# A change to a kernel

A Trainium2 kernel in Tile for eight cores. Each change is traced through the code before it is run; then its result is given, and at the end why.

## The inputs

From the reference program:

~~~python
D_MODEL = 1024
BATCH = 1
SEQ = 1024
DEPTH = 1
MIX_WIDTH = D_MODEL
GLA_WIDTH = MIX_WIDTH // 2
GLA_HEADS = 4
GLA_DV = GLA_WIDTH // GLA_HEADS
GLA_DK = GLA_DV // 2
GLA_GATE_RANK = 16
GLA_GATE_NORMALIZER = 16.0
GLA_CHUNK = 64
SB_WIDTH = MIX_WIDTH - GLA_WIDTH
SB_HEAD_DIM = 64
SB_HEADS = SB_WIDTH // SB_HEAD_DIM
SB_BLOCK = 128
MEM_LEN = 256
MEM_HEADS = 4
MEM_HEAD_DIM = D_MODEL // MEM_HEADS
D_FF = -(-8 * D_MODEL // (3 * 256)) * 256
RMS_EPS = 1e-6
GLA_QK_W = GLA_HEADS * GLA_DK
GLA_V_W = GLA_HEADS * GLA_DV
IN_SIZES = (GLA_QK_W, GLA_QK_W, GLA_V_W, GLA_V_W, GLA_GATE_RANK, SB_WIDTH, SB_WIDTH, SB_WIDTH)
D_IN = sum(IN_SIZES)
kernel_name = "hybrid_gla_stickbreaking_memxattn_swiglu"
_drawn_inputs = setup_float32
def setup_float32(seed: int = 0) -> dict:
    key = jax.random.key(0)
    ks = jax.random.split(key, 24)
    f32 = jnp.float32
    def w(k, shape, fan_in):
        return jax.random.normal(k, (DEPTH,) + shape, f32) * (fan_in ** -0.5)
    def gain(k, n):
        return 1.0 + 0.01 * jax.random.normal(k, (DEPTH, n), f32)
    return {
        "x": jax.random.normal(ks[0], (BATCH, SEQ, D_MODEL), f32),
        "mem": jax.random.normal(ks[1], (BATCH, MEM_LEN, D_MODEL), f32),
        "mix_norm_w": gain(ks[2], D_MODEL),
        "w_in": w(ks[3], (D_MODEL, D_IN), D_MODEL),
        "w_gk_up": w(ks[4], (GLA_GATE_RANK, GLA_QK_W), GLA_GATE_RANK),
        "b_gk": 0.1 * jax.random.normal(ks[5], (DEPTH, GLA_QK_W), f32),
        "gla_norm_w": gain(ks[6], GLA_DV),
        "sb_norm_w": gain(ks[7], SB_HEAD_DIM),
        "w_out": w(ks[8], (MIX_WIDTH, D_MODEL), MIX_WIDTH),
        "xattn_norm_w": gain(ks[9], D_MODEL),
        "mem_norm_w": gain(ks[10], D_MODEL),
        "w_mq": w(ks[11], (D_MODEL, D_MODEL), D_MODEL),
        "w_mkv": w(ks[12], (D_MODEL, 2 * D_MODEL), D_MODEL),
        "mq_norm_w": gain(ks[13], MEM_HEAD_DIM),
        "mk_norm_w": gain(ks[14], MEM_HEAD_DIM),
        "w_mo": w(ks[15], (D_MODEL, D_MODEL), D_MODEL),
        "ffn_norm_w": gain(ks[16], D_MODEL),
        "w_gate_up": w(ks[17], (D_MODEL, 2 * D_FF), D_MODEL),
        "w_down": w(ks[18], (D_FF, D_MODEL), D_FF),
    }
def setup_float32(seed=0):
    import zlib
    import numpy as np
    out = dict(_drawn_inputs(seed))
    spreads = {}
    factors = {'mix_norm_w': 4.708,
     'b_gk': 3.433,
     'gla_norm_w': 8.0,
     'sb_norm_w': 8.0,
     'xattn_norm_w': 8.0,
     'mem_norm_w': 8.0,
     'mq_norm_w': 8.0,
     'mk_norm_w': 8.0,
     'ffn_norm_w': 8.0}
    for name, (base, spread) in spreads.items():
        noise = np.random.default_rng([zlib.crc32(name.encode()), seed]).standard_normal(out[name].shape)
        drawn = base * np.exp(spread * noise) if base else spread * noise
        out[name] = __import__('jax').numpy.asarray(drawn.astype(out[name].dtype))
    for name, factor in factors.items():
        out[name] = (out[name] * factor).astype(out[name].dtype)
    return out
def setup_inputs():
    return {k: jnp.asarray(v).astype(jnp.bfloat16) for k, v in setup_float32(0).items()}
~~~

## The kernel

This version passes the check below. Parts that the changes do not touch are left out, as marked.

~~~python
import contextlib
import numpy as np
import concourse.bass as bass
from concourse import mybir
G = [list(range(8))]
F32 = mybir.dt.float32
F16 = mybir.dt.float16
BF16 = mybir.dt.bfloat16
U16 = mybir.dt.uint16
ACT = mybir.ActivationFunctionType
ALU = mybir.AluOpType
X = mybir.AxisListType.X
EPS = 1e-6
CH = ("core_a", "core_b", "hbm")
LEVELS = (64, 32, 16, 8, 4, 2, 1)
I_ONES, I_PRE, I_SUF, I_ID, I_NEG = 7, 8, 9, 10, 11
def input_shard_spec():
    return {"w_mkv": (None, None, CH)}
def _constants():
# ... lines 20 to 33 left out
    ident = np.eye(128)
# ... lines 35 to 37 left out
    par = np.zeros((8, 128, 4), np.float32)
# ... lines 39 to 46 left out
def kernel(tc, ins, outs):
# ... lines 48 to 52 left out
    w_in = ins["w_in"][0]
    xin = ins["x"][0]
    MM = nc.tensor.matmul
    ET = mybir.EngineType
    with (
        tc.sbuf_pool(name="slots", bufs=6, reuse_waits="tile") as wp,
# ... lines 59 to 63 left out
    ):
        def big(name="big"):
            return pbig.tile([128, 1024], F32, name=name, tag="big")
        def small(dt=F32, n=512, p=128):
            return psml.tile([p, n], dt, name="small", tag="small")
        def pt8(dt=F16):
            return psml.tile([128, 8, 128], dt, name="small", tag="small")
# ... lines 71 to 73 left out
        cp = ea.enter_context(tc.sbuf_pool(name="sta", bufs=1))
        sa = ea.enter_context(tc.sbuf_pool(name="stb", bufs=2))
        xa = slot("xa")
        hT = slot("hT")
        def load_x(t):
            nc.sync.dma_start(out=xa[:, t, :], in_=xin[t * 128:(t + 1) * 128, :])
        cf = pp.tile([128, 12, 128], F16, name="cf")
# ... lines 81 to 89 stand in the diff
        nc.vector.memset(eps[:], EPS)
        dum = pp.tile([128, 1], F32, name="dum")
        wz = cp.tile([128, 512], BF16, name="wz")
        nc.vector.memset(wz[:], 0.5)
        ones_f = pp.tile([128, 128], F32, name="ones_f")
        nc.vector.memset(ones_f[:], 1.0)
        zeros = cp.tile([128, 1], F16, name="zeros")
        nc.vector.memset(zeros[:], 0.0)
        ones_b = pp.tile([128, 1], BF16, name="ones_b")
        nc.vector.memset(ones_b[:], 1.0)
        def preload(fn):
            nc.scalar.activation(dum[:], eps[:], fn)
        def warm(n):
            ps = small()
# ... lines 104 to 116 stand in the diff
        wB = rawf[:, 1024:2048].rearrange("p (k c) -> p k c", k=8)
        wV = rawf[:, 2048:3584].rearrange("p (k c) -> p k c", k=8)
        wG = rawf[:, 3584:4608].rearrange("p (k c) -> p k c", k=8)
        mem_sb = rawf[:, 4608:6656].rearrange("p (a d) -> p a d", a=2)
        wAf = cp.tile([128, 8, 128], F16, name="wAf")
        wBf = cp.tile([128, 8, 128], F16, name="wBf")
        wCf = cp.tile([128, 8, 320], F16, name="wCf")
        wGf = cp.tile([128, 8, 128], F16, name="wGf")
        def wcols(col, n):
            return w_in[:, bass.ds(col, n)].rearrange("(k p) c -> p k c", p=128)
        def bc8(t, n):
            return t[:].unsqueeze(2).to_broadcast([128, 8, n])
        def load_w(name, src):
            t = slot(name)
            v = src.rearrange("(k p) n -> p k n", p=128)
            for k in range(8):
                nc.sync.dma_start(out=t[:, k], in_=v[:, k])
# ... lines 134 to 143 stand in the diff
            load_x(t)
        nc.sync.dma_start(out=wV[:, :, 0:64], in_=wcols(pid * 64 + 2576, 64))
        nc.sync.dma_start(out=wV[:, :, 64:192], in_=wcols(hd * 2 + 512, 128))
        bgk = cp.tile([128, 64], BF16, name="bgk")
        nc.sync.dma_start(out=bgk[:], in_=ins["b_gk"][0, bass.ds(hd, 64)].partition_broadcast(128))
        nc.sync.dma_start(out=wG, in_=wcols(hd * 2 + 1024, 128))
        nc.sync.dma_start(out=mem_sb, in_=ins["mem"][0].rearrange("(a p) d -> p a d", p=128))
        pr = pp.tile([128, 4], F32, name="pr")
        nc.sync.dma_start(out=pr[:], in_=c_par[bass.ds(pid, 1)].rearrange("o p c -> (o p) c"))
# ... lines 153 to 157 left out
        sbw = pp.tile([128, 1], BF16, name="sbw")
        for b in range(2):
            nc.sync.dma_start(out=sbw[b * 64:b * 64 + 64, :], in_=ins["sb_norm_w"][0].rearrange("(p k) -> p k", k=1))
        wmkv = cp.tile([128, 8, 256], BF16, name="wmkv")
        nc.sync.dma_start(out=wmkv[:], in_=ins["w_mkv"][0].rearrange("(k p) c -> p k c", p=128))
        memw = col("memw", ins["mem_norm_w"][0], 8)
        nc.sync.dma_start(out=cf[:, 0:10, :], in_=cfv[:, 0:10, :])
        sel = cp.tile([128, 7, 128], U16, name="sel")
        nc.sync.dma_start(out=sel[:], in_=c_sel[:].rearrange("p (a b) -> p a b", a=7))
        mkw = col("mkw", ins["mk_norm_w"][0], 2)
        mqw = col("mqw", ins["mq_norm_w"][0], 2)
        xaw = col("xaw", ins["xattn_norm_w"][0], 8)
        ffw = col("ffw", ins["ffn_norm_w"][0], 8)
        xr = pp.tile([128, 1024], BF16, name="xr")
        nc.sync.dma_start(out=xr[0:64, :], in_=xin[bass.ds(pid * 64, 64), :])
# ... lines 173 to 198 stand in the diff
        qs = cp.tile([128, 1024], F16, name="qs")
        ks = cp.tile([128, 1024], F16, name="ks")
        tk = cp.tile([128, 8, 320], F16, name="tk")
        def sumsq(src, dst, act):
            junk = sp.tile([128, 1024], BF16, name="junk" if act else "junkv", bufs=1)
            if act:
                nc.scalar.activation(junk[:], src, ACT.Square, accum_out=dst)
            else:
                V_.scalar_tensor_tensor(out=junk[:], in0=src, scalar=1.0, in1=src, op0=ALU.mult, op1=ALU.mult, accum_out=dst)
        def tr8(dst, src, act):
            pt = pt8(BF16)
            for k in range(8):
                nc.tensor.transpose(pt[:, k, :], src[:, k * 128:(k + 1) * 128], idb[:])
            if act:
                nc.scalar.activation(dst, pt[:], ACT.Copy)
            else:
                V_.tensor_copy(dst, pt[:])
        def do_x(t, dve_ss):
            tr8(hT[:, :, t * 128:(t + 1) * 128], xa[:, t, :], dve_ss)
            sumsq(xa[:, t, :], ss[:, t:t + 1], not dve_ss)
        def mm_F(w, n):
            ps = small()
# ... lines 221 to 236 stand in the diff
        def xtr(t, act):
# ... lines 238 to 254 stand in the diff
            for c0 in range(0, S, 512):
                c1 = min(S, c0 + 512)
                MM(z[:, c0:c1], lhsT=qs[0:64, i * 128:(i + 1) * 128], rhs=ks[0:64, c0:c1], start=True, stop=c1 != S)
            MM(z[:, S - 128:S], lhsT=ident, rhs=neg, start=False, stop=True)
# ... lines 259 to 307 stand in the diff
        def load_gu(c, pool=wp):
            j0 = c * 4
            nj = min(4, 22 - j0)
            t = slot("wgu_t", (128, 8, 2, 512), pool=pool)
            for b in range(2):
                o = b * 2816 + j0 * 128
                for k in range(0, 8, 2):
                    nc.sync.dma_start(out=t[:, k:k + 2, b, 0:nj * 128], in_=wgu[:, k:k + 2, o:o + nj * 128])
            wgs[c] = t
        def load_dn(c, pool=wp):
            t = slot("wdn_t", pool=pool)
            for k in range(min(8, 22 - c * 8)):
                nc.sync.dma_start(out=t[:, k], in_=wdn[:, c * 8 + k, :])
            wd[c] = t
# ... lines 322 to 339 stand in the diff
            A = At[i]
# ... lines 341 to 356 stand in the diff
            for k in range(8):
                MM(ps[:, 0:320], lhsT=hT[:, k, i * 128:(i + 1) * 128], rhs=wCf[:, k, :], start=k == 0, stop=k == 7)
            pT_[i] = ps
        def ev_T(i):
            nc.scalar.activation(tk[:, i, :], pT_[i][:, 0:320], ACT.Copy, scale=RS[:, i:i + 1])
        uu = cp.tile([128, 8, 64], F32, name="uu")
        go = cp.tile([128, 512], F32, name="go")
        g = cp.tile([128, 8, 64], F16, name="g")
        gw = cp.tile([128, 4, 64], F16, name="gw")
        vw = cp.tile([128, 4, 128], F16, name="vw")
        own_v = bass.ds(par_v * 4, 4)
        mT = cp.tile([128, 2, 8, 128], BF16, name="mT")
        kvr = cp.tile([128, 2, 256], F32, name="kvr", tag="wmkvr")
# ... lines 370 to 376 stand in the diff
                for k in range(8):
                    MM(ps[:, 0:256], lhsT=mT[:, a, k, :], rhs=wmf[:, k, :], start=k == 0, stop=k == 7)
                kvps.append(ps)
        def mem_kv_ev():
# ... lines 381 to 427 stand in the diff
                for c in range(4):
                    cs = slice(q * 512 + c * 128, q * 512 + (c + 1) * 128)
# ... lines 430 to 463 stand in the diff
        def lev(ps, xk, xq, q, hh, c, j0, j1, i0, i1):
            sl = slice(hh * 64, hh * 64 + 64)
            o = c * 128
            MM(ps[j0:j1, o + i0:o + i1], lhsT=xk[sl, q, o + j0:o + j1], rhs=xq[sl, q, o + i0:o + i1], start=True, stop=True, skip_group_check=True)
        def level(xk, xq, q, hh):
            ps = small()
            for c in range(4):
                lev(ps, xk, xq, q, hh, c, 0, 128, 0, 128)
# ... lines 472 to 543 stand in the diff
        kn = cp.tile([128, 2, 256], F16, name="kn", tag="est")
        for a in range(2):
            V_.tensor_scalar(out=kn[:, a, :], in0=kvr[:, a, :], scalar1=rk[:, a:a + 1], scalar2=None, op0=ALU.mult)
        ptk = pt8()
# ... lines 548 to 574 stand in the diff
        V_.tensor_tensor(out=kT[:], in0=ptk[:, 0:4, :].rearrange("p (d a) m -> p d (a m)", d=2), in1=mkk[:].unsqueeze(2).to_broadcast([128, 2, 256]), op=ALU.mult)
# ... lines 576 to 582 stand in the diff
            cc.wait_inc(recv, inc, acquire=[kva[:]])
        ea.close()
        eb = contextlib.ExitStack()
        qp = eb.enter_context(tc.sbuf_pool(name="post", bufs=1, reuse_waits="tile"))
        lp = eb.enter_context(tc.sbuf_pool(name="late", bufs=2, reuse_waits="tile"))
        gte = qp.tile([1, 8], F16, name="gte")
        nc.sync.dma_start(out=gte[:], in_=ogr[0:1, 0, 0:8])
        load_gu(2)
        load_gu(3, lp)
# ... lines 592 to 599 left out
        def resid_T(ps, res, xo, w8, w8f, dst, mms, ss2):
            xh = qp.tile([128, 1024], F16, name="r_h", bufs=1)
            junk = qp.tile([128, 512], BF16, name="r_junk", bufs=1)
# ... lines 603 to 606 left out
            for n in range(2):
                pt = psml.tile([128, 4, 128], F16, name="small", tag="small")
# ... lines 609 to 619 left out
        def rstd2(ss2, name):
            st = qp.tile([128, 1], F32, name=name + "_t")
# ... lines 622 to 631 left out
        r1s = qp.tile([128, 1], F32, name="r1s")
        V_.tensor_scalar(out=r1s[:], in0=r1[:], scalar1=r1[:], scalar2=1.0 / 256, op0=ALU.mult, op1=ALU.mult)
# ... lines 634 to 644 left out
        psc = [small(), small()]
        pss = small()
        mx = qp.tile([128, 4], F32, name="mx")
        for hp in range(2):
            for h in range(2):
                for d in range(2):
                    MM(psc[hp][:, h * 256:(h + 1) * 256], lhsT=qT[:, (hp * 2 + h) * 2 + d, :], rhs=kva[:, hp * 2 + h, d, :], start=d == 0, stop=d == 1)
            V_.tensor_reduce(out=mx[:, hp * 2:hp * 2 + 2], in_=psc[hp][:].rearrange("p (h m) -> p h m", h=2), axis=X, op=ALU.max)
        for h in range(4):
# ... lines 654 to 663 stand in the diff
        pe = qp.tile([128, 4, 256], F16, name="pe")
        sm = qp.tile([128, 4], F32, name="sm")
        rs = qp.tile([128, 4], F32, name="rs")
        pT = qp.tile([128, 4, 2, 128], F16, name="pT")
        om = qp.tile([128, 8, 128], F16, name="om")
# ... lines 669 to 675 stand in the diff
                V_.tensor_scalar(out=pe[:, h, :], in0=pe[:, h, :], scalar1=rs[:, h:h + 1], scalar2=None, op0=ALU.mult)
            pt = psml.tile([128, 4, 128], F16, name="small", tag="small")
            for h in range(2):
                for a in range(2):
                    nc.tensor.transpose(pt[:, h * 2 + a, :], pe[:, hp * 2 + h, a * 128:(a + 1) * 128], ident)
            V_.tensor_copy(pT[:, hp * 2:hp * 2 + 2].rearrange("p h a t -> p (h a) t"), pt[:])
# ... lines 682 to 688 left out
        po2 = [small(), small()]
        for n in range(2):
            for c in range(4):
                MM(po2[n][:], lhsT=om[:, c, :], rhs=w_mo[:, c, n * 512:(n + 1) * 512], start=c == 0, stop=False)
        def mm_mo(n, ns):
            for c in range(4, 8):
                MM(po2[n][:], lhsT=om[:, c, :], rhs=w_mo[:, c, ns], start=False, stop=c == 7)
# ... lines 696 to 702 stand in the diff
        act = qp.tile([128, 22, 128], BF16, name="act")
        for j0 in range(0, 22, 4):
# ... lines 705 to 707 left out
            pg = [small(), small()]
# ... lines 709 to 725 left out
        for q, (c0, c1) in enumerate(pieces):
            ps = small()
# ... lines 728 to 733 left out
        with tc.collective(replica_groups=G, shared_outs=[yas[:]], sems=len(pieces)) as cc:
            def send(q):
                c0, c1 = pieces[q]
                return cc.remote_dma_broadcast_einops(yas[:, :, c0:c1], ys[q][:], remote_sem=cc.sems[q], repeat="R p f -> S p R f")
            incs = [send(0), send(1)]
            for q, (c0, c1) in enumerate(pieces):
                if q + 2 < len(pieces):
                    incs.append(send(q + 2))
                cc.wait_inc(cc.sems[q], incs[q], acquire=[yas[:, :, c0:c1]])
# ... lines 743 to 746 left out
~~~

## The check

Each version is built for the chip and then run in the instruction-level simulator with its race detector on. The run must end, and the outputs must be finite and agree with the reference within bounds. A version can fail by a data race, a semaphore race, a deadlock, NaN or inf, wrong values, a read of memory that it has not written, or a refusal by the build. The simulator fills memory that was never written with NaN and refuses most reads of bytes that still belong to an earlier tile. Tile gives a tile its slot at its first write; tiles of one tag take their slots in the order in which the code first writes them, while other ready work may be reordered; a deadlock over slots is found when the kernel is built. The race detector takes semaphore waits and drains, with what follows from them, as order. Queue order serves between TensorE's matmuls and transposes, except in the row-tile case below; on another engine it does not order a compute instruction's write after an earlier compute instruction's read, whatever the distance. It also counts as data races, when nothing orders them, two engines on one PSUM bank and 32-partition quadrant, reads included; two matmuls from different row tiles of one tiling mode into one bank and quadrant; and two Pool instructions in which different Q7 cores both read or both write the same 16 partitions, the cores being counted from each operand's start partition. A wait on an engine's compute instruction covers its earlier compute instructions. Most reads of SBUF or PSUM bytes last written under another tensor's name are refused, padding included.

## Change 1, to the kernel above

~~~diff
--- before.py
+++ after.py
@@ -81,9 +81,7 @@
         cfv = c_f[:].rearrange("p (a b) -> p a b", a=12)
         nc.scalar.dma_start(out=cf[:, 10:12, :], in_=cfv[:, 10:12, :])
         wn = cp.tile([128, 8], BF16, name="wn")
-        nc.scalar.dma_start(out=wn[:], in_=ins["mix_norm_w"][0].rearrange("(k p) -> p k", p=128))
         wgk = cp.tile([128, 8, 16], BF16, name="wgk")
-        nc.scalar.dma_start(out=wgk[:], in_=w_in[:, 1536:1552].rearrange("(k p) c -> p k c", p=128))
         ident = cf[:, I_ID, :]
         neg = cf[:, I_NEG, :]
         eps = pp.tile([128, 1], F32, name="eps")
@@ -104,13 +102,18 @@
             for _ in range(n):
                 MM(ps[:], lhsT=wz[:, 0:128], rhs=wz[:], start=True, stop=True)
         preload(ACT.Sqrt)
-        load_x(0)
-        load_x(1)
+        for t in range(4):
+            load_x(t)
+        nc.sync.dma_start(out=wn[:], in_=ins["mix_norm_w"][0].rearrange("(k p) -> p k", p=128))
         pid = nc.sync.partition_id()
         par = pid % 2
         hd = (pid // 2) * 64
         par_t = nc.tensor.partition_id() % 2
         par_v = nc.vector.partition_id() % 2
+        par_a = nc.scalar.partition_id() % 2
+        par_g = nc.gpsimd.partition_id() % 2
+        mhalf = pp.tile([128, 1], F32, name="mhalf")
+        nc.vector.memset(mhalf[:], -0.5)
         raw = slot("raw")
         rawf = raw[:].rearrange("p a b -> p (a b)")
         wA = rawf[:, 0:1024].rearrange("p (k c) -> p k c", k=8)
@@ -134,10 +137,9 @@
             return t
         nc.sync.dma_start(out=wA[:, :, 0:64], in_=wcols(pid * 64 + 1552, 64))
         nc.sync.dma_start(out=wA[:, :, 64:128], in_=wcols(hd, 64))
-        load_x(2)
-        load_x(3)
         nc.sync.dma_start(out=wB[:, :, 0:64], in_=wcols(pid * 64 + 2064, 64))
         nc.sync.dma_start(out=wB[:, :, 64:128], in_=wcols(hd + 256, 64))
+        nc.sync.dma_start(out=wgk[:], in_=w_in[:, 1536:1552].rearrange("(k p) c -> p k c", p=128))
         wup = cp.tile([16, 64], BF16, name="wup")
         nc.sync.dma_start(out=wup[:], in_=ins["w_gk_up"][0][:, bass.ds(hd, 64)])
         for t in range(4, 8):
@@ -173,26 +175,28 @@
         nc.sync.dma_start(out=xr[64:128, :], in_=xin[bass.ds(pid * 64 + 512, 64), :])
         w_out = load_w("w_out", ins["w_out"][0])
         G_, V_ = nc.gpsimd, nc.vector
-        G_.tensor_tensor(out=wAf[:, :, 0:64], in0=wA[:, :, 0:64], in1=bc8(wn, 64), op=ALU.mult)
         wn8 = cp.tile([128, 8], F32, name="wn8")
         V_.tensor_scalar(out=wn8[:], in0=wn[:], scalar1=0.125, scalar2=None, op0=ALU.mult)
+        G_.tensor_tensor(out=wAf[:, :, 0:64], in0=wA[:, :, 0:64], in1=bc8(wn, 64), op=ALU.mult)
         G_.tensor_tensor(out=wBf[:, :, 64:128], in0=wB[:, :, 64:128], in1=bc8(wn, 64), op=ALU.mult)
-        G_.tensor_copy(wCf[:, :, 64:128], wBf[:, :, 64:128])
-        G_.tensor_tensor(out=wCf[:, :, 0:64], in0=wV[:, :, 0:64], in1=bc8(wn, 64), op=ALU.mult)
-        G_.tensor_tensor(out=wCf[:, :, 128:256], in0=wV[:, :, 64:192], in1=bc8(wn, 128), op=ALU.mult)
-        G_.tensor_tensor(out=wGf[:], in0=wG, in1=bc8(wn, 128), op=ALU.mult)
         wmf = cp.tile([128, 8, 256], F16, name="wmf")
-        G_.tensor_tensor(out=wmf[:], in0=wmkv[:], in1=bc8(memw, 256), op=ALU.mult)
+        def fold_T():
+            G_.tensor_tensor(out=wCf[:, :, 128:256], in0=wV[:, :, 64:192], in1=bc8(wn, 128), op=ALU.mult)
+            G_.tensor_tensor(out=wGf[:], in0=wG, in1=bc8(wn, 128), op=ALU.mult)
+            G_.tensor_tensor(out=wmf[:], in0=wmkv[:], in1=bc8(memw, 256), op=ALU.mult)
+        Pt = [cp.tile([128, 1026], F16, name=f"P{b}") for b in range(2)]
+        for b in range(2):
+            V_.memset(Pt[b][:, 1025:1026], 1.0)
+        def pow_rs(out, t, n):
+            G_.tensor_tensor(out=out, in0=t, in1=mhalf[:].to_broadcast([128, n]), op=ALU.pow)
         def rstd_of(ss, n, inv, name, pool=sp):
             s = pool.tile([128, n], F32, name=name + "_s")
-            nc.scalar.activation(s[:], ss, ACT.Sqrt, bias=eps[:], scale=inv)
+            G_.tensor_scalar(out=s[:], in0=ss, scalar1=inv, scalar2=EPS, op0=ALU.mult, op1=ALU.add)
             r = pool.tile([128, n], F32, name=name + "_r")
-            nc.vector.reciprocal(r[:], s[:])
+            pow_rs(r[:], s[:], n)
             return r
         idb = cp.tile([128, 128], BF16, name="idb")
-        V_.tensor_copy(idb[:], ident)
         idf = pp.tile([128, 128], F32, name="idf")
-        V_.tensor_copy(idf[:], ident)
         ss = cp.tile([128, 8], F32, name="ss")
         RS = cp.tile([128, 8], F32, name="RS")
         RB = cp.tile([128, 1024], F32, name="RB")
@@ -221,16 +225,30 @@
             for k in range(8):
                 MM(ps[:, 0:512], lhsT=w[:, k, :], rhs=hT[:, k, n * 512:(n + 1) * 512], start=k == 0, stop=k == 7)
             return ps
-        def mk_RB(n):
+        def mk_rs(n):
+            r4 = RS[:, n * 4:n * 4 + 4]
             st = sp.tile([128, 4], F32, name="st4")
-            nc.scalar.activation(st[:], ss[:, n * 4:n * 4 + 4], ACT.Sqrt, bias=eps[:], scale=1.0 / 1024)
+            if n == 0:
+                nc.scalar.activation(st[:], ss[:, 0:4], ACT.Sqrt, bias=eps[:], scale=1.0 / 1024)
+                V_.reciprocal(r4, st[:])
+            else:
+                G_.tensor_scalar(out=st[:], in0=ss[:, 4:8], scalar1=1.0 / 1024, scalar2=EPS, op0=ALU.mult, op1=ALU.add)
+                pow_rs(r4, st[:], 4)
+        def mk_dg(n):
             r4 = RS[:, n * 4:n * 4 + 4]
-            V_.reciprocal(r4, st[:])
             dg = sp.tile([128, 4, 128], F32, name="dg", bufs=1, tag="junkv")
             V_.tensor_tensor(out=dg[:], in0=idf[:].unsqueeze(1).to_broadcast([128, 4, 128]), in1=r4.unsqueeze(2).to_broadcast([128, 4, 128]), op=ALU.mult)
+            return dg
+        def mm_RB(dg):
             ps = small()
             MM(ps[:, 0:512], lhsT=ones_f[:], rhs=dg[:].rearrange("p a b -> p (a b)"), start=True, stop=True)
-            nc.scalar.activation(RB[:, n * 512:(n + 1) * 512], ps[:, 0:512], ACT.Copy)
+            return ps
+        def ev_RB(ps, n, act):
+            d = RB[:, n * 512:(n + 1) * 512]
+            if act:
+                nc.scalar.activation(d, ps[:, 0:512], ACT.Copy)
+            else:
+                V_.tensor_copy(d, ps[:, 0:512])
         def ev_F(ps, dst, n):
             ns = slice(n * 512, (n + 1) * 512)
             V_.tensor_tensor(out=dst[:, ns], in0=ps[:, 0:512], in1=RB[:, ns], op=ALU.mult)
@@ -238,17 +256,17 @@
             tr8(hT[:, :, t * 128:(t + 1) * 128], xa[:, t, :], act)
         def xss(t, act):
             sumsq(xa[:, t, :], ss[:, t:t + 1], act)
-        def wprime():
-            wgkT = cp.tile([16, 8, 128], BF16, name="wgkT")
+        wgkT = cp.tile([16, 8, 128], BF16, name="wgkT")
+        def wprime_T():
             ptw = pt8(BF16)
             for k in range(8):
                 nc.tensor.transpose(ptw[0:16, k, :], wgk[:, k, :], idb[:])
-            nc.scalar.activation(wgkT[:], ptw[0:16], ACT.Copy)
+            V_.tensor_copy(wgkT[:], ptw[0:16])
+        def wprime():
             pw = small()
             for k in range(8):
                 MM(pw[:, k * 64:(k + 1) * 64], lhsT=wgkT[:, k, :], rhs=wup[:], start=True, stop=True)
             V_.tensor_tensor(out=wCf[:, :, 256:320], in0=pw[:].rearrange("p (a b) -> p a b", a=8), in1=bc8(wn, 64), op=ALU.mult)
-        z0_ = {}
         def sb_z(i):
             S = (i + 1) * 128
             z = big("z")
@@ -259,49 +277,45 @@
             zs[i] = z
         zs = {}
         ssm = cp.tile([128, 2], F32, name="ssm")
-        warm(4)
-        xtr(0, False)
-        xss(0, True)
-        xtr(1, True)
-        xtr(2, False)
-        xss(1, True)
+        V_.tensor_copy(idb[:], ident)
+        V_.tensor_copy(idf[:], ident)
+        warm(6)
+        for t in range(4):
+            xtr(t, False)
+            xss(t, True)
+            warm(1)
+        mk_rs(0)
+        preload(ACT.Sigmoid)
+        warm(2)
         V_.tensor_tensor(out=wAf[:, :, 64:128], in0=wA[:, :, 64:128], in1=bc8(wn8, 64), op=ALU.mult)
+        dg0 = mk_dg(0)
         V_.tensor_tensor(out=wBf[:, :, 0:64], in0=wB[:, :, 0:64], in1=bc8(wn, 64), op=ALU.mult)
-        xtr(3, True)
-        xss(2, True)
-        xss(3, False)
+        pr0 = mm_RB(dg0)
+        ev_RB(pr0, 0, True)
         pa0 = mm_F(wAf, 0)
         pb0 = mm_F(wBf, 0)
-        mk_RB(0)
-        xtr(4, False)
-        xtr(5, True)
         ev_F(pa0, qs, 0)
         ev_F(pb0, ks, 0)
+        xtr(4, False)
         xss(4, True)
-        xtr(6, False)
-        xss(5, False)
-        xtr(7, False)
-        xss(6, True)
-        xss(7, True)
-        wprime()
+        wprime_T()
+        xtr(5, False)
+        xss(5, True)
         sb_z(0)
         sb_z(1)
-        pa1 = mm_F(wAf, 1)
-        pb1 = mm_F(wBf, 1)
-        mk_RB(1)
-        ev_F(pa1, qs, 1)
-        ev_F(pb1, ks, 1)
-        preload(ACT.Sigmoid)
-        for a in range(2):
-            jkm = sp.tile([128, 1024], BF16, name="junkm", tag="junkv", bufs=1)
-            nc.scalar.activation(jkm[:], mem_sb[:, a, :], ACT.Square, accum_out=ssm[:, a:a + 1])
+        xtr(6, True)
+        xss(6, False)
+        xtr(7, False)
+        xss(7, True)
+        mk_rs(1)
+        fold_T()
+        wprime()
         qq = cp.tile([128, 512], F16, name="qq")
         kk = cp.tile([128, 512], F16, name="kk")
-        for s, d in ((qs, qq), (ks, kk)):
-            nc.sync.dma_start(out=d[0:64, :], in_=s[64:128, bass.ds(par * 512, 512)])
-            nc.sync.dma_start(out=d[64:128, :], in_=s[64:128, bass.ds(par * 512, 512)])
-        w_mq = load_w("w_mq", ins["w_mq"][0])
-        w_mo = load_w("w_mo", ins["w_mo"][0])
+        def load_own():
+            for s, d in ((qs, qq), (ks, kk)):
+                nc.sync.dma_start(out=d[0:64, :], in_=s[64:128, bass.ds(par * 512, 512)])
+                nc.sync.dma_start(out=d[64:128, :], in_=s[64:128, bass.ds(par * 512, 512)])
         wgu = ins["w_gate_up"][0].rearrange("(k p) c -> p k c", p=128)
         wdn = ins["w_down"][0].rearrange("(k p) c -> p k c", p=128)
         wgs, wd = {}, {}
@@ -322,18 +336,25 @@
         osb = cp.tile([128, 8, 64], F32, name="osb")
         ssb = cp.tile([128, 8], F32, name="ssb")
         At = {}
-        def sb_head(i):
+        mb = {}
+        def sb_sig(i):
             S = (i + 1) * 128
             z = zs[i]
             m = sa.tile([128, 1024], F32, name="m_sb", bufs=2)
             be = sa.tile([128, 1024], F16, name="be_sb", bufs=3)
             nc.scalar.activation(m[:, 0:S], z[:, 0:S], ACT.Sigmoid, scale=-0.125)
             nc.scalar.activation(be[:, 0:S], z[:, 0:S], ACT.Sigmoid, scale=0.125)
-            P = sa.tile([128, 1026], F16, name="P_sb")
-            nc.gpsimd.memset(P[:, S + 1:S + 2], 1.0)
-            V_.tensor_tensor_scan(out=P[:, 1:S + 1][:, ::-1], data0=m[:, 0:S][:, ::-1], data1=zeros[:].to_broadcast([128, S]), initial=1.0, op0=ALU.mult, op1=ALU.add)
+            mb[i] = (m, be)
+        def sb_scan(i):
+            S = (i + 1) * 128
+            m, be = mb[i]
+            P = Pt[i % 2]
+            V_.tensor_tensor_scan(out=P[:, 1025 - S:1025][:, ::-1], data0=m[:, 0:S][:, ::-1], data1=zeros[:].to_broadcast([128, S]), initial=1.0, op0=ALU.mult, op1=ALU.add)
+        def sb_A(i):
+            S = (i + 1) * 128
+            m, be = mb[i]
             A = sa.tile([128, 1024], F16, name="A_sb")
-            V_.tensor_tensor(out=A[:, 0:S], in0=be[:, 0:S], in1=P[:, 2:S + 2], op=ALU.mult)
+            V_.tensor_tensor(out=A[:, 0:S], in0=be[:, 0:S], in1=Pt[i % 2][:, 1026 - S:1026], op=ALU.mult)
             At[i] = A
         ats = {}
         def sb_tr(i):
@@ -341,16 +362,22 @@
             pt = pt8()
             for j in range(i + 1):
                 nc.tensor.transpose(pt[:, j, :], A[:, j * 128:(j + 1) * 128], ident)
+            ats[i] = pt
+        def sb_at(i):
             at = sa.tile([128, 8, 128], F16, name="at_sb")
-            V_.tensor_copy(at[:, 0:i + 1, :], pt[:, 0:i + 1, :])
+            V_.tensor_copy(at[:, 0:i + 1, :], ats[i][:, 0:i + 1, :])
             ats[i] = at
         def sb_av(i):
             po = small()
             for j in range(i + 1):
                 MM(po[:, 0:64], lhsT=ats[i][:, j, :], rhs=tk[:, j, 0:64], start=j == 0, stop=j == i)
+            pos[i] = po
+        def sb_osb(i):
+            po = pos[i]
             nc.scalar.activation(osb[:, i, :], po[:, 0:64], ACT.Copy)
             jk = sa.tile([128, 64], F32, name="jk")
             nc.scalar.activation(jk[:], po[:, 0:64], ACT.Square, accum_out=ssb[:, i:i + 1])
+        pos = {}
         pT_ = {}
         def proj_T(i):
             ps = small()
@@ -370,7 +397,10 @@
         ssk = cp.tile([128, 2], F32, name="ssk")
         def mem_tr():
             for a in range(2):
-                tr8(mT[:, a], mem_sb[:, a, :], a == 0)
+                tr8(mT[:, a], mem_sb[:, a, :], True)
+            for a in range(2):
+                jkm = sp.tile([128, 1024], BF16, name="junk", bufs=1)
+                nc.scalar.activation(jkm[:], mem_sb[:, a, :], ACT.Square, accum_out=ssm[:, a:a + 1])
         def mem_kv():
             for a in range(2):
                 ps = small()
@@ -381,47 +411,65 @@
             for a in range(2):
                 nc.scalar.activation(kvr[:, a, :], kvps[a][:, 0:256], ACT.Copy)
         kvps = []
-        for i in range(8):
+        own_a = bass.ds(par_a * 4, 4)
+        own_g = bass.ds(par_g * 4, 4)
+        V_.tensor_tensor(out=wCf[:, :, 0:64], in0=wV[:, :, 0:64], in1=bc8(wn, 64), op=ALU.mult)
+        V_.tensor_copy(wCf[:, :, 64:128], wBf[:, :, 64:128])
+        pa1 = mm_F(wAf, 1)
+        sb_sig(0)
+        sb_sig(1)
+        pb1 = mm_F(wBf, 1)
+        sb_z(2)
+        dg1 = mk_dg(1)
+        pr1 = mm_RB(dg1)
+        ev_RB(pr1, 1, True)
+        sb_scan(0)
+        ev_F(pa1, qs, 1)
+        sb_A(0)
+        ev_F(pb1, ks, 1)
+        load_own()
+        w_mq = load_w("w_mq", ins["w_mq"][0])
+        w_mo = load_w("w_mo", ins["w_mo"][0])
+        sb_z(3)
+        sb_tr(0)
+        proj_T(0)
+        sb_scan(1)
+        sb_at(0)
+        sb_A(1)
+        proj_T(1)
+        for i in range(2, 8):
             if i < 7:
-                proj_T(i)
-            if i == 6:
-                proj_T(7)
-            sb_head(i)
-            if 1 <= i < 7:
-                ev_T(i - 1)
-            if i == 6:
+                sb_sig(i)
+                ev_T(i - 2)
+                if i == 6:
+                    ev_T(5)
+            else:
+                sb_sig(7)
                 ev_T(6)
                 ev_T(7)
-                gp = small()
-                for k in range(8):
-                    MM(gp[:], lhsT=wGf[:, k, :], rhs=hT[:, k, bass.ds(par_t * 512, 512)], start=k == 0, stop=k == 7)
-                V_.tensor_tensor(out=uu[:], in0=tk[:, :, 256:320], in1=bgk[:].unsqueeze(1).to_broadcast([128, 8, 64]), op=ALU.add)
-            if i == 7:
-                nc.scalar.activation(g[:], uu[:], ACT.Softplus, scale=-1.0)
-                preload(ACT.Exp)
-                V_.tensor_tensor(out=go[:], in0=gp[:], in1=RB[:, bass.ds(par_v * 512, 512)], op=ALU.mult)
-                V_.tensor_copy(gw[:], g[:, own_v, :])
-                V_.tensor_copy(vw[:], tk[:, own_v, 128:256])
-            if i >= 1:
-                sb_tr(i - 1)
+                preload(ACT.Softplus)
+            if i < 6:
+                proj_T(i)
+            elif i == 6:
+                proj_T(6)
+                proj_T(7)
+            sb_tr(i - 1)
+            sb_av(i - 2)
             if i < 6:
                 sb_z(i + 2)
-            if i >= 2:
-                sb_av(i - 2)
-            if i == 1:
-                mem_tr()
+            if i < 7:
+                sb_osb(i - 2)
+            if i == 7:
+                V_.tensor_tensor(out=uu[:], in0=tk[:, :, 256:320], in1=bgk[:].unsqueeze(1).to_broadcast([128, 8, 64]), op=ALU.add)
+            sb_scan(i)
+            sb_at(i - 1)
+            sb_A(i)
+        nc.scalar.activation(gw[:], uu[:, own_a, :], ACT.Softplus, scale=-1.0)
+        nc.scalar.activation(g[:], uu[:], ACT.Softplus, scale=-1.0)
+        preload(ACT.Exp)
+        sb_osb(5)
+        G_.tensor_copy(vw[:], tk[:, own_g, 128:256])
         load_gu(0)
-        load_gu(1)
-        mem_kv()
-        mem_kv_ev()
-        et = small()
-        for c in range(4):
-            o = et[:, c * 64:(c + 1) * 64]
-            MM(o, lhsT=cf[:, I_SUF, :], rhs=g[:, c, :], start=True, stop=c == 3)
-            for d in range(c + 1, 4):
-                MM(o, lhsT=cf[:, I_ONES, :], rhs=g[:, d, :], start=False, stop=d == 3)
-        for c in range(4):
-            MM(et[:, (4 + c) * 64:(5 + c) * 64], lhsT=cf[:, I_SUF, :], rhs=gw[:, c, :], start=True, stop=True)
         def levels(pairs):
             e = big("e")
             for q, (a, b) in enumerate(pairs):
@@ -430,34 +478,50 @@
                     MM(e[0:64, cs], lhsT=gw[:, c, :], rhs=cf[:, a, :], start=True, stop=True)
                     MM(e[64:128, cs], lhsT=gw[:, c, :], rhs=cf[:, b, :], start=True, stop=True)
             return e
-        def expo(e):
+        def expo_a(e):
             es = sa.tile([128, 2, 512], F16, name="es", tag="be_sb", bufs=3)
             nc.scalar.activation(es[:].rearrange("p a b -> p (a b)"), e[:], ACT.Exp)
+            return es
+        def mul_q(es, eng):
             xq = sa.tile([128, 2, 512], F16, name="xq", tag="A_sb")
-            xk = sa.tile([128, 2, 512], F16, name="xk", tag="at_sb")
-            V_.tensor_tensor(out=xq[:], in0=es[:], in1=qq[:].unsqueeze(1).to_broadcast([128, 2, 512]), op=ALU.mult)
-            V_.tensor_tensor(out=xk[:], in0=es[:], in1=kk[:].unsqueeze(1).to_broadcast([128, 2, 512]), op=ALU.mult)
-            return es, xq, xk
+            eng.tensor_tensor(out=xq[:], in0=es[:], in1=qq[:].unsqueeze(1).to_broadcast([128, 2, 512]), op=ALU.mult)
+            return xq
+        def mul_k(es, eng):
+            xk = sa.tile([128, 2, 512], F16, name="xk", tag="m_sb")
+            eng.tensor_tensor(out=xk[:], in0=es[:], in1=kk[:].unsqueeze(1).to_broadcast([128, 2, 512]), op=ALU.mult)
+            return xk
         e1 = levels(((I_PRE, 6), (4, 5)))
         e0 = levels(((0, 1), (2, 3)))
+        et = small()
+        for c in range(4):
+            MM(et[:, (4 + c) * 64:(5 + c) * 64], lhsT=cf[:, I_SUF, :], rhs=gw[:, c, :], start=True, stop=True)
+        for c in range(4):
+            o = et[:, c * 64:(c + 1) * 64]
+            MM(o, lhsT=cf[:, I_SUF, :], rhs=g[:, c, :], start=True, stop=c == 3)
+            for d in range(c + 1, 4):
+                MM(o, lhsT=cf[:, I_ONES, :], rhs=g[:, d, :], start=False, stop=d == 3)
+        es1 = expo_a(e1)
+        es0 = expo_a(e0)
         est = cp.tile([128, 8, 64], F16, name="est")
         nc.scalar.activation(est[:].rearrange("p a b -> p (a b)"), et[:], ACT.Exp)
         sb_tr(7)
-        es1, xq1, xk1 = expo(e1)
-        es0, xq0, xk0 = expo(e0)
         sb_av(6)
+        pa = small()
+        for c in range(4):
+            cs = slice(c * 128, (c + 1) * 128)
+            MM(pa[:, cs], lhsT=kk[0:64, cs], rhs=qq[0:64, cs], start=True, stop=True)
+        xq1 = mul_q(es1, V_)
+        sb_at(7)
+        xk1 = mul_k(es1, V_)
+        xq0 = mul_q(es0, G_)
+        xk0 = mul_k(es0, V_)
         sb_av(7)
-        for a in range(2):
-            jk = sp.tile([128, 1024], BF16, name="junk", bufs=1)
-            nc.scalar.activation(jk[:, 0:256], kvr[:, a, :], ACT.Square, accum_out=ssk[:, a:a + 1])
-        tg = cp.tile([128, 512], F32, name="tg", tag="wgkT")
-        nc.scalar.activation(tg[:], go[:], ACT.Tanh, scale=0.5)
-        preload(ACT.Sqrt)
-        rm_s = sp.tile([128, 2], F32, name="rm_s")
-        nc.scalar.activation(rm_s[:], ssm[:], ACT.Sqrt, bias=eps[:], scale=1.0 / 1024)
+        sb_osb(6)
+        sb_osb(7)
+        rs_ = rstd_of(ssb[:], 8, 1.0 / 64, "sbn")
         kd = cp.tile([128, 8, 64], F16, name="kd")
+        V_.tensor_tensor(out=kd[:, 4:8, :], in0=est[:, 4:8, :], in1=tk[:, own_v, 64:128], op=ALU.mult)
         V_.tensor_tensor(out=kd[:, 0:4, :], in0=est[:, 0:4, :], in1=tk[:, 0:4, 64:128], op=ALU.mult)
-        V_.tensor_tensor(out=kd[:, 4:8, :], in0=est[:, 4:8, :], in1=tk[:, own_v, 64:128], op=ALU.mult)
         dec = cp.tile([64, 4], F32, name="dec")
         V_.tensor_copy(dec[:], es1[0:64, 0, :].rearrange("p (a b) -> p a b", a=4)[:, :, 127])
         AT = cp.tile([128, 4, 128], F16, name="AT")
@@ -472,72 +536,99 @@
             return ps
         def pred(l, ps):
             V_.copy_predicated(AT[:], sel[:, l, :].unsqueeze(1).to_broadcast([128, 4, 128]), ps[:].rearrange("p (a b) -> p a b", a=4))
-        pa = small()
-        for c in range(4):
-            cs = slice(c * 128, (c + 1) * 128)
-            MM(pa[:, cs], lhsT=kk[0:64, cs], rhs=qq[0:64, cs], start=True, stop=True)
+        def lev2():
+            ps = small()
+            for c in range(4):
+                lev(ps, xk0, xq0, 0, 1, c, 0, 32, 32, 64)
+                lev(ps, xk0, xq0, 0, 1, c, 64, 96, 96, 128)
+                lev(ps, xk0, xq0, 0, 0, c, 0, 64, 64, 128)
+            return ps
         V_.tensor_tensor(out=AT[:], in0=pa[:].rearrange("p (a b) -> p a b", a=4), in1=ident.unsqueeze(1).to_broadcast([128, 4, 128]), op=ALU.mult)
         pl6 = level(xk1, xq1, 0, 1)
         pl4 = level(xk1, xq1, 1, 0)
-        pred(6, pl6)
-        pl5 = level(xk1, xq1, 1, 1)
-        pred(4, pl4)
-        pl3 = level(xk0, xq0, 1, 1)
-        pred(5, pl5)
-        pl2 = level(xk0, xq0, 1, 0)
-        for c in range(4):
-            lev(pl2, xk0, xq0, 0, 1, c, 0, 32, 32, 64)
-            lev(pl2, xk0, xq0, 0, 1, c, 64, 96, 96, 128)
-            lev(pl2, xk0, xq0, 0, 0, c, 0, 64, 64, 128)
-        rs_ = rstd_of(ssb[:], 8, 1.0 / 64, "sbn")
-        rm = sp.tile([128, 2], F32, name="rm")
-        V_.reciprocal(rm[:], rm_s[:])
-        rm2 = sp.tile([128, 2], F32, name="rm2")
-        V_.scalar_tensor_tensor(out=rm2[:], in0=rm[:], scalar=1.0 / 256, in1=rm[:], op0=ALU.mult, op1=ALU.mult)
-        on = cp.tile([128, 8, 2, 64], F16, name="on", tag="wAf")
-        for b in range(2):
-            V_.tensor_tensor(out=on[:, :, b, :], in0=osb[:], in1=rs_[:].unsqueeze(2).to_broadcast([128, 8, 64]), op=ALU.mult)
-        pton = pt8()
-        for i in range(8):
-            nc.tensor.transpose(pton[:, i, :], on[:, i].rearrange("p a b -> p (a b)"), ident)
-        pred(3, pl3)
         pu = small()
         for c in range(4):
             MM(pu[0:64, 0:128], lhsT=kd[:, c, :], rhs=tk[:, c, 128:256], start=c == 0, stop=c == 3)
         for c in range(3):
             MM(pu[0:64, (c + 1) * 128:(c + 2) * 128], lhsT=kd[:, 4 + c, :], rhs=vw[:, c, :], start=True, stop=True)
+        Sf = cp.tile([64, 4, 128], F32, name="Sf", tag="qs")
+        Sh = cp.tile([64, 4, 128], F16, name="Sh")
+        def sf(c):
+            if c == 0:
+                V_.tensor_scalar(out=Sf[:, 0, :], in0=pu[0:64, 0:128], scalar1=pr[0:64, 2:3], scalar2=None, op0=ALU.mult)
+            else:
+                V_.scalar_tensor_tensor(out=Sf[:, c, :], in0=Sf[:, c - 1, :], scalar=dec[:, c - 1:c], in1=pu[0:64, c * 128:(c + 1) * 128], op0=ALU.mult, op1=ALU.add)
+        on = cp.tile([128, 8, 2, 64], F16, name="on", tag="wAf")
+        for b in range(2):
+            G_.tensor_tensor(out=on[:, :, b, :], in0=osb[:], in1=rs_[:].unsqueeze(2).to_broadcast([128, 8, 64]), op=ALU.mult)
+        pred(6, pl6)
+        sf(0)
+        pred(4, pl4)
+        sf(1)
+        gp = small()
+        for k in range(8):
+            MM(gp[:], lhsT=wGf[:, k, :], rhs=hT[:, k, bass.ds(par_t * 512, 512)], start=k == 0, stop=k == 7)
+        load_gu(1)
+        pl5 = level(xk1, xq1, 1, 1)
+        pl3 = level(xk0, xq0, 1, 1)
+        V_.tensor_tensor(out=go[:], in0=gp[:], in1=RB[:, bass.ds(par_v * 512, 512)], op=ALU.mult)
+        sf(2)
+        pred(5, pl5)
+        sf(3)
+        G_.tensor_copy(Sh[:], Sf[:])
+        pl2 = lev2()
+        pred(3, pl3)
         pred(0, pl2)
-        swm = cp.tile([128, 1], F32, name="swm")
-        V_.tensor_tensor(out=swm[:], in0=sbw[:], in1=pr[:, 3:4], op=ALU.mult)
-        oTs = cp.tile([128, 8, 2, 64], F16, name="oTs", tag="wBf")
-        V_.tensor_scalar(out=oTs[:].rearrange("p r h a -> p h r a"), in0=pton[:].rearrange("p (h i) (b a) -> p h (i b) a", h=2, b=2), scalar1=swm[:], scalar2=None, op0=ALU.mult)
-        osr = pp.tile([128, 8, 128], F16, name="osr")
-        with tc.collective(replica_groups=G, shared_outs=[osr[:]], sems=1) as cc:
-            (recv,) = cc.sems
-            inc = cc.remote_dma_broadcast_einops(osr[:], oTs[:].rearrange("p r h a -> p r (h a)"), remote_sem=recv, rearrange="R p S f -> S p R f")
-            cc.wait_inc(recv, inc, acquire=[osr[:]])
-        Sf = cp.tile([64, 4, 128], F32, name="Sf", tag="wGf")
-        Sh = cp.tile([64, 4, 128], F16, name="Sh")
-        V_.tensor_scalar(out=Sf[:, 0, :], in0=pu[0:64, 0:128], scalar1=pr[0:64, 2:3], scalar2=None, op0=ALU.mult)
-        for c in range(1, 4):
-            V_.scalar_tensor_tensor(out=Sf[:, c, :], in0=Sf[:, c - 1, :], scalar=dec[:, c - 1:c], in1=pu[0:64, c * 128:(c + 1) * 128], op0=ALU.mult, op1=ALU.add)
-        V_.tensor_copy(Sh[:], Sf[:])
+        tg = cp.tile([128, 512], F32, name="tg", tag="wgkT")
+        nc.scalar.activation(tg[:], go[:], ACT.Tanh, scale=0.5)
         og = big("og")
         for c in range(4):
             cs = slice(c * 128, (c + 1) * 128)
             MM(og[:, cs], lhsT=AT[:, c, :], rhs=vw[:, c, :], start=True, stop=False)
             MM(og[:, cs], lhsT=xq1[0:64, 0, cs], rhs=Sh[:, c, :], start=False, stop=True)
+        pton = pt8()
+        for i in range(8):
+            nc.tensor.transpose(pton[:, i, :], on[:, i].rearrange("p a b -> p (a b)"), ident)
+        ssg = cp.tile([128, 4], F32, name="ssg")
+        for c in range(4):
+            jk = sa.tile([128, 128], F32, name="jk2")
+            nc.scalar.activation(jk[:], og[:, c * 128:(c + 1) * 128], ACT.Square, accum_out=ssg[:, c:c + 1])
+        swm = cp.tile([128, 1], F32, name="swm")
+        V_.tensor_tensor(out=swm[:], in0=sbw[:], in1=pr[:, 3:4], op=ALU.mult)
+        oTs = cp.tile([128, 8, 2, 64], F16, name="oTs", tag="wBf")
+        V_.tensor_scalar(out=oTs[:].rearrange("p r h a -> p h r a"), in0=pton[:].rearrange("p (h i) (b a) -> p h (i b) a", h=2, b=2), scalar1=swm[:], scalar2=None, op0=ALU.mult)
         gs = cp.tile([128, 512], F32, name="gs", tag="uu")
         V_.scalar_tensor_tensor(out=gs[:], in0=tg[:], scalar=1.0, in1=go[:], op0=ALU.add, op1=ALU.mult)
         glh = cp.tile([128, 1], F32, name="glh")
         V_.tensor_scalar(out=glh[:], in0=glw[:], scalar1=0.5, scalar2=None, op0=ALU.mult)
-        oss = pp.tile([128, 4, 128], F16, name="oss")
-        V_.tensor_tensor(out=oss[:], in0=osr[:, 0:8:2, :], in1=osr[:, 1:8:2, :], op=ALU.add)
-        sk = sp.tile([128, 2], F32, name="sk")
+        rg = rstd_of(ssg[:], 4, 1.0 / 128, "gn")
+        osr = pp.tile([128, 8, 128], F16, name="osr")
+        ogr = pp.tile([128, 8, 64], F16, name="ogr")
+        kva = pp.tile([128, 8, 2, 256], F16, name="kva")
+        on2 = cp.tile([128, 4, 128], F16, name="on2", tag="wz")
+        V_.tensor_tensor(out=on2[:], in0=og[:, 0:512].rearrange("p (a b) -> p a b", a=4), in1=rg[:].unsqueeze(2).to_broadcast([128, 4, 128]), op=ALU.mult)
+        pt = pt8()
+        for c in range(4):
+            nc.tensor.transpose(pt[:, c, :], on2[:, c, :], ident)
+        oTg = cp.tile([128, 8, 64], F16, name="oTg")
+        V_.scalar_tensor_tensor(out=oTg[:].rearrange("p a b -> p (a b)"), in0=pt[:, 0:4, :].rearrange("p a b -> p (a b)"), scalar=glh[:], in1=gs[:], op0=ALU.mult, op1=ALU.mult)
+        with tc.collective(replica_groups=G, shared_outs=[osr[:], ogr[:]], sems=2) as cc:
+            i0 = cc.remote_dma_broadcast_einops(osr[:], oTs[:].rearrange("p r h a -> p r (h a)"), remote_sem=cc.sems[0], rearrange="R p S f -> S p R f")
+            i1 = cc.remote_dma_broadcast_einops(ogr[:], oTg[:], remote_sem=cc.sems[1], rearrange="R p S f -> S p R f")
+            cc.wait_inc(cc.sems[0], i0, acquire=[osr[:]])
+            cc.wait_inc(cc.sems[1], i1, acquire=[ogr[:]])
+        mem_tr()
+        mem_kv()
+        mem_kv_ev()
         for a in range(2):
-            nc.scalar.activation(sk[:, a:a + 1], ssk[:, a:a + 1], ACT.Sqrt, bias=eps[:], scale=rm2[:, a:a + 1])
-        rk = sp.tile([128, 2], F32, name="rk")
-        V_.reciprocal(rk[:], sk[:])
+            jk = sp.tile([128, 1024], BF16, name="junk", bufs=1)
+            nc.scalar.activation(jk[:, 0:256], kvr[:, a, :], ACT.Square, accum_out=ssk[:, a:a + 1])
+        rm = rstd_of(ssm[:], 2, 1.0 / 1024, "rm")
+        rm2 = sp.tile([128, 2], F32, name="rm2")
+        V_.scalar_tensor_tensor(out=rm2[:], in0=rm[:], scalar=1.0 / 256, in1=rm[:], op0=ALU.mult, op1=ALU.mult)
+        skm = sp.tile([128, 2], F32, name="skm")
+        V_.tensor_tensor(out=skm[:], in0=ssk[:], in1=rm2[:], op=ALU.mult)
+        rk = rstd_of(skm[:], 2, 1.0, "rk")
         V_.tensor_tensor(out=rk[:], in0=rk[:], in1=rm[:], op=ALU.mult)
         rv = sp.tile([128, 2], F32, name="rv")
         V_.tensor_scalar(out=rv[:], in0=rm[:], scalar1=pr[:, 1:2], scalar2=None, op0=ALU.mult)
@@ -548,27 +639,12 @@
         for a in range(2):
             for d in range(2):
                 nc.tensor.transpose(ptk[:, d * 2 + a, :], kn[:, a, d * 128:(d + 1) * 128], ident)
+        oss = pp.tile([128, 4, 128], F16, name="oss")
+        V_.tensor_tensor(out=oss[:], in0=osr[:, 0:8:2, :], in1=osr[:, 1:8:2, :], op=ALU.add)
         po1 = [small(), small()]
         for n in range(2):
             for j in range(4):
                 MM(po1[n][:], lhsT=oss[:, j, :], rhs=w_out[:, 4 + j, n * 512:(n + 1) * 512], start=j == 0, stop=False)
-        ssg = cp.tile([128, 4], F32, name="ssg")
-        for c in range(4):
-            jk = sa.tile([128, 128], F32, name="jk2")
-            nc.scalar.activation(jk[:], og[:, c * 128:(c + 1) * 128], ACT.Square, accum_out=ssg[:, c:c + 1])
-        rg = rstd_of(ssg[:], 4, 1.0 / 128, "gn")
-        on2 = cp.tile([128, 4, 128], F16, name="on2", tag="wz")
-        V_.tensor_tensor(out=on2[:], in0=og[:, 0:512].rearrange("p (a b) -> p a b", a=4), in1=rg[:].unsqueeze(2).to_broadcast([128, 4, 128]), op=ALU.mult)
-        pt = pt8()
-        for c in range(4):
-            nc.tensor.transpose(pt[:, c, :], on2[:, c, :], ident)
-        oTg = cp.tile([128, 8, 64], F16, name="oTg")
-        V_.scalar_tensor_tensor(out=oTg[:].rearrange("p a b -> p (a b)"), in0=pt[:, 0:4, :].rearrange("p a b -> p (a b)"), scalar=glh[:], in1=gs[:], op0=ALU.mult, op1=ALU.mult)
-        ogr = pp.tile([128, 8, 64], F16, name="ogr")
-        with tc.collective(replica_groups=G, shared_outs=[ogr[:]], sems=1) as cc:
-            (recv,) = cc.sems
-            inc = cc.remote_dma_broadcast_einops(ogr[:], oTg[:], remote_sem=recv, rearrange="R p S f -> S p R f")
-            cc.wait_inc(recv, inc, acquire=[ogr[:]])
         mkk = cp.tile([128, 2], F32, name="mkk")
         V_.tensor_scalar(out=mkk[:], in0=mkw[:], scalar1=pr[:, 0:1], scalar2=None, op0=ALU.mult)
         kT = cp.tile([128, 2, 256], F16, name="kT", tag="kd")
@@ -576,7 +652,6 @@
         kvm = cp.tile([128, 2, 256], F16, name="kvm")
         for a in range(2):
             V_.scalar_tensor_tensor(out=kvm[:, a, :], in0=kvr[:, a, :], scalar=rv[:, a:a + 1], in1=kT[:, a, :], op0=ALU.mult, op1=ALU.add)
-        kva = pp.tile([128, 8, 2, 256], F16, name="kva")
         with tc.collective(replica_groups=G, shared_outs=[kva[:]], sems=1) as cc:
             (recv,) = cc.sems
             inc = cc.remote_dma_broadcast_einops(kva[:], kvm[:], remote_sem=recv, repeat="R p a f -> S p R a f")
@@ -654,10 +729,9 @@
             for d in range(2):
                 MM(pss[:, h:h + 1], lhsT=sqq[:, h * 2 + d, :], rhs=ones_b[:], start=d == 0, stop=d == 1)
         st = qp.tile([128, 4], F32, name="q_st")
-        nc.scalar.activation(st[:], pss[:, 0:4], ACT.Sqrt, bias=eps[:], scale=r1s[:])
-        preload(ACT.Exp)
+        V_.tensor_scalar(out=st[:], in0=pss[:, 0:4], scalar1=r1s[:], scalar2=EPS, op0=ALU.mult, op1=ALU.add)
         rq = qp.tile([128, 4], F32, name="rq")
-        V_.reciprocal(rq[:], st[:])
+        pow_rs(rq[:], st[:], 4)
         V_.tensor_scalar(out=rq[:], in0=rq[:], scalar1=r1[:], scalar2=1.0 / 16, op0=ALU.mult, op1=ALU.mult)
         nb = qp.tile([128, 4], F32, name="nb")
         V_.scalar_tensor_tensor(out=nb[:], in0=mx[:], scalar=-1.0, in1=rq[:], op0=ALU.mult, op1=ALU.mult)
@@ -669,7 +743,7 @@
         po = [big("po0"), big("po1")]
         for h in range(4):
             nc.scalar.activation(pe[:, h, :], psc[h // 2][:, h % 2 * 256:(h % 2 + 1) * 256], ACT.Exp, bias=nb[:, h:h + 1], scale=rq[:, h:h + 1], accum_out=sm[:, h:h + 1])
-        preload(ACT.Sqrt)
+        preload(ACT.Silu)
         for hp in range(2):
             for h in range(hp * 2, hp * 2 + 2):
                 V_.reciprocal(rs[:, h:h + 1], sm[:, h:h + 1])
@@ -696,7 +770,6 @@
         h3 = qp.tile([128, 8, 128], F16, name="h3")
         resid_T(po2, x1, x2, ffw, fff, h3, mm_mo, ss2)
         r2 = rstd2(ss2, "r2")
-        preload(ACT.Silu)
         RB2 = qp.tile([128, 128], F32, name="RB2")
         dg2 = qp.tile([128, 128], F32, name="dg2")
         V_.tensor_scalar(out=dg2[:], in0=idf[:], scalar1=r2[:], scalar2=None, op0=ALU.mult)
~~~

### Trace

1. The diff, in order.
 - Loads: `wn` and `wgk` move to the sync queue; four `load_x` come first; `mhalf` is new.
 - Folds: part goes to `fold_T` on GpSimd, `wCf[:, :, 0:128]` to VectorE. `Pt` (two [128,1026] tiles) replaces `P_sb`.
 - `rstd_of` and `mk_rs(1)` use GpSimd with `ALU.pow`. `mk_RB` is split into `mk_rs`, `mk_dg`, `mm_RB`, `ev_RB` (tags `st4`, `junkv`, `small`).
 - Projections: new order, `load_own`, later `w_mq`/`w_mo` loads.
 - Stick-breaking: `sb_head` is split into `sb_sig`/`sb_scan`/`sb_A`; `sb_tr`/`sb_at`, `sb_av`/`sb_osb`.
 - Memory branch: `mem_tr`, `mem_kv` move behind the collective of `osr` and `ogr`, so `raw` lives longer.
 - GLA: `xk` takes tag `m_sb`, `Sf` tag `qs`; `lev2` is new; `load_gu(1)` follows `gp`.
 - Collectives: `osr` and `ogr` share one block with two semaphores. The tail swaps Sqrt for pow and moves preloads.

2. Are the folds complete before use? `wAf` 0:64 is GpSimd, 64:128 VectorE; `wBf` has the halves swapped; both precede `mm_F(wAf, 0)` and `mm_F(wBf, 0)`. `wCf` has 320 columns: 0:64 and 64:128 by VectorE, 128:256 in `fold_T`, 256:320 in `wprime`. All come before `proj_T(0)`. `wgkT` is written by `wprime_T` before `wprime`. No column is missing.

3. Does the new `P` indexing give the same product? For i=0, S=128: the scan writes 897:1025 reversed, and `sb_A` reads 898:1026, whose last element 1025 is the memset 1.0. For i=7, S=1024: it writes 1:1025, reads 2:1026. Middle i=3, S=512: writes 513:1025, reads 514:1026. Element j of A gets the product over m from j+1 on, as the old `P[:, 2:S + 2]` gave. `Pt[i % 2]` is reused two trips later, behind `sb_A` on tracked tiles. Closed.

4. Are the GpSimd operands legal? `pow_rs`, `rstd_of`, `mul_q(es0, G_)`, `on`, `Sh`, `vw` all use SBUF tiles (`ss`, `ssb`, `ssg`, `ssm`, `skm`, `es0`, `osb`, `Sf`, `tk`), and every start partition is 0, so each Q7 core keeps its own partitions. The Trainium skill bars GpSimd from PSUM; `pss` is read by `V_.tensor_scalar` first, and only `st` goes to GpSimd. Whether the builder takes pow in a GpSimd `tensor_tensor` is not stated; no printed line speaks against it. The dynamic slices use their own engines' ids: `own_a` on ScalarE, `own_g` on GpSimd, `own_v` on VectorE.

5. Can the slots deadlock? The `slots` pool has 6: `xa`, `hT`, `raw`, `w_out`, `w_mq`, `w_mo`. The seventh, `load_gu(0)`, can take `xa`, last read by the x transposes and sums. The eighth, `load_gu(1)`, needs `hT`, whose last reader is `gp`, printed directly above it. `load_gu(2)` can take `raw` after `mem_tr`. None of these waits points backward.

6. Tags: `m_sb` (2) goes m6, m7, `xk1`, `xk0`; scans 6 and 7 come earlier. `A_sb` (2): `xq1` follows `sb_tr(6)`, `xq0` follows `sb_tr(7)`. `be_sb` (3): `es1` and `es0` replace be5 and be6, read by `sb_A(5)` and `sb_A(6)`. `Sf` in `qs`: 4·128·4 = 2048 bytes against 1024·2 = 2048; the last `qs` readers are `sb_z(7)` and `load_own`. `junkv` (1): `dg0`, junkv of x tile 6, `dg1`, each reader preceding the next write. These close.

7. PSUM tiles. The pool's `bufs` line is left out. Peak live `small` tiles: in trip i=2, projections 1 and 2, transpose 1, av 0, that is four; in trip 6, projections 6 and 7, transpose 5, av 4, again four, after `ev_T(4)` and `ev_T(5)` free theirs. Later `pu`, `gp`, `pl5`, `pl3` make four, and `go`'s read and `pred(5, pl5)` free some for `pl2`. Four one-bank slots beside two two-bank `big` tiles would fill the eight banks exactly. No cycle appears in the printed order.

8. Do the level tiles get every byte that their readers take? `level` runs `lev(ps, xk, xq, q, hh, c, 0, 128, 0, 128)` for c = 0..3, so `pl6`, `pl4`, `pl5`, `pl3` have all 128 rows and 512 columns written. The old `pl2` was `pl2 = level(xk0, xq0, 1, 0)` followed by three smaller `lev` calls per c that overwrote sub-blocks.

9. The new `lev2` opens with `ps = small()` and has only the three smaller calls. For c=0 they write rows 0:32 × columns 32:64, rows 64:96 × columns 96:128, and rows 0:64 × columns 64:128. For c=3 the same with o=384. Nothing writes rows 96:128 at all, rows 32:64 × columns 0:64, rows 0:32 × columns 0:32, or rows 64:96 × columns 0:96. Is the full product issued elsewhere? The removed lines hold the only `level(xk0, xq0, 1, 0)`; the added calls are `level(xk1, xq1, 0, 1)`, `(1, 0)`, `(1, 1)` and `level(xk0, xq0, 1, 1)`. It is gone.

10. Who reads those bytes? `pred(0, pl2)` runs `V_.copy_predicated(AT[:], ..., ps[:].rearrange("p (a b) -> p a b", a=4))`, whose data operand covers all 128 partitions and 512 columns. The bank's slot was last held by an earlier `small` tile (transposes, `pa`, `pl6` and so on), so the rest of `pl2` still belongs to that tile. No memset of `pl2` exists.

11. Could the mask spare the read? The operand spans the whole tile whatever the mask. The `sel` contents are left out, but `levels(((0, 1), (2, 3)))` puts LEVELS[2]=16 in q=1, hh=0, exactly the dropped call, and no remaining `pred` delivers that level (calls are 6, 4, 5, 3, 0). The needed entries, such as row 0 with column 16 in rows 0:32 × columns 0:32, lie in the unwritten parts. Either way the read meets foreign bytes.

12. Remaining places, briefly. The joint collective has semaphore 0 for `osr` and 1 for `ogr`, each waited with its own increment. `pa` waits on `qq`/`kk` from `load_own`, issued long before. `kn` in tag `est` is written after `kd` has read `est`. Moved preloads change only table switches, because a load is placed before each activation that needs one. In `lev2`, the two row halves use outputs of 32 and 64 rows, so no pair in one quadrant shares a tiling mode.

13. Weighing: only step 10 gives a fault, and it occurs on every schedule, since no instruction fills the rest of `pl2`. It is met at `pred(0, pl2)`, before any output exists for comparison. The forecast is a refused read of bytes that the tile never wrote.

Verdict before the run: it reads memory that it has not written, or goes out of bounds (chance of passing: 4 in 100).

### Result

The version read memory that it had not written, or went out of bounds.

~~~text
concourse.bass_interp.WorkerFailure: Worker process crashed during simulation: 1 (exit code 1), 2 (exit code 1), 3 (exit code 1), 4 (exit code 1), 5 (exit code 1), 6 (exit code 1), 7 (exit code 1), 8 (exit code 1)
Worker 1 raised RuntimeError: Attempt to read data for psum tensor small_907 (id: 65) accessed memory that's potentially conflicting with
- small_874 (line 68, id: 62)
(The other workers' errors are in this exception's `raised`, and on stderr.)
~~~

## Trying a fix

Steps 9 and 10 of the trace already found this fault. The refused `small_907` fits `pl2`, and its foreign bytes last belonged to `small_874`, created by `small()` on line 68. `lev2` must first issue the dropped full product, whose level `sel` also needs; a memset would leave that level missing.

~~~diff
--- before.py
+++ after.py
@@ -538,5 +538,5 @@
             V_.copy_predicated(AT[:], sel[:, l, :].unsqueeze(1).to_broadcast([128, 4, 128]), ps[:].rearrange("p (a b) -> p a b", a=4))
         def lev2():
-            ps = small()
+            ps = level(xk0, xq0, 1, 0)
             for c in range(4):
                 lev(ps, xk0, xq0, 0, 1, c, 0, 32, 32, 64)
~~~

`level` fills all 128 rows and 512 columns, and the three smaller calls then overwrite their sub-blocks, as in the version that passed. The patch adds no tile, so slot order and space stay the same, and the build had already accepted them. What remains is unseen code after `pred(0, pl2)`: the joint collective, the moved memory branch, and the accuracy of the pow steps. Their recount shows no fault, so passing is likely. Chance of passing: 87 in 100.

The patched version passed the check.

The run confirms the cause and that the patch cures the fault; the patched version was not run on a chip. `lev2` again fills all of `pl2` and computes the dropped level. Nothing of the change is given up except the omission itself, and the code shows no other place to mend. That `sel` needs this level rests on its left-out contents. The hunks of change 1 passed together, and no run tested them alone.

## Why change 1 failed

The check's stated rule decides: most reads of bytes that still belong to an earlier tile are refused, and this one was. A write to part of a PSUM tile gives it only the bytes written, and the data operand of `V_.copy_predicated` spans the whole tile.

Before the change, `pl2 = level(xk0, xq0, 1, 0)` filled 128 rows × 512 columns before the smaller calls overwrote parts.

A chip would likely be harmed too (not run): level index 2 is never computed, so the predicated copy would take stale PSUM values there, though the `sel` contents are left out.

The trace in hindsight. The forecast of a refused read was right; steps 9 and 10 decided it, and their recounted ranges stand. Step 9 errs in listing all four remaining `level` calls as added: those of `pl6` and `pl4` are unchanged lines, which does not alter its conclusion.

Step 12 has one false claim: "no pair in one quadrant shares a tiling mode". The first smaller call at c=0 and at c=1 both write rows 0:32 with the same shape. They are safe because they also share the row tile, partitions 64:128.

Step 7 rests on the left-out pool line, step 5 on the left-out `slot`, and step 11 on left-out mask contents. The runs settle that pow on GpSimd, doubted in step 4, is accepted and, as the patched version passed, that the slots and banks suffice.

To carry over. When a helper replaces a full-tile matmul followed by partial overwrites, count the rows and columns that its remaining calls write against everything that the reader's operand spans, mask or not.
